# A change to a kernel

A Trainium2 kernel in Tile. Each change is traced through the code before it is run; then its result is given, and at the end why.

## The inputs

From the reference program:

~~~python
D_MODEL = 1024
BATCH = 1
SEQ = 512
DEPTH = 1
CTX_LEN = 256
GRID_W = 64
CONV_W = 1024
CONV_K = 31
LRU_W = 1024
LRU_HEADS = 16
LRU_HD = LRU_W // LRU_HEADS
LRU_CONV_K = 4
LRU_PAD = ((LRU_CONV_K - 1) // 2, LRU_CONV_K // 2)
LRU_C = 8.0
FFN_W = 2560
FFN_K = 3
N_MOD = 6
EPS = 1e-6
IN_W = 2 * CONV_W + 2 * LRU_W + 2 * D_MODEL
SPLIT_IN = (2 * CONV_W, 2 * CONV_W + LRU_W, 2 * CONV_W + 2 * LRU_W)
kernel_name = 'hybrid_conformer_rglru_prefix_dit'
_drawn_inputs = setup_inputs
def setup_inputs(seed: int = 0) -> dict:
    key = jax.random.key(seed)
    ks = jax.random.split(key, 32)
    def nrm(k, shape, scale):
        return jax.random.normal(k, shape, jnp.float32) * scale
    def gain(k, shape):
        return 1.0 + 0.05 * jax.random.normal(k, shape, jnp.float32)
    u = jax.random.uniform(ks[21], (DEPTH, 2, LRU_W), jnp.float32, minval=0.9, maxval=0.999)
    a = u ** (1.0 / LRU_C)
    lam = jnp.log(a) - jnp.log1p(-a)
    return {
        'x': nrm(ks[0], (BATCH, SEQ, D_MODEL), 1.0),
        'c': nrm(ks[1], (BATCH, D_MODEL), 1.0),
        'ctx': nrm(ks[2], (BATCH, CTX_LEN, D_MODEL), 1.0),
        'c_ctx': nrm(ks[3], (D_MODEL,), 1.0),
        'w_ada': nrm(ks[4], (DEPTH, D_MODEL, N_MOD * D_MODEL), 0.5 * D_MODEL ** -0.5),
        'b_ada': nrm(ks[5], (DEPTH, N_MOD * D_MODEL), 0.02),
        'g_pre_mix': gain(ks[6], (DEPTH, D_MODEL)),
        'g_post_mix': gain(ks[7], (DEPTH, D_MODEL)),
        'g_pre_ffn': gain(ks[8], (DEPTH, D_MODEL)),
        'g_post_ffn': gain(ks[9], (DEPTH, D_MODEL)),
        'w_in': nrm(ks[10], (DEPTH, D_MODEL, IN_W), D_MODEL ** -0.5),
        'dw_conv': nrm(ks[11], (DEPTH, CONV_K, CONV_W), CONV_K ** -0.5),
        'ln_conv_g': gain(ks[12], (DEPTH, CONV_W)),
        'ln_conv_b': nrm(ks[13], (DEPTH, CONV_W), 0.02),
        'w_proj_conv': nrm(ks[14], (DEPTH, CONV_W, D_MODEL), CONV_W ** -0.5),
        'lru_conv_w': nrm(ks[15], (DEPTH, LRU_CONV_K, LRU_W), LRU_CONV_K ** -0.5),
        'lru_conv_b': nrm(ks[16], (DEPTH, LRU_W), 0.02),
        'w_rgate': nrm(ks[17], (DEPTH, 2, LRU_HEADS, LRU_HD, LRU_HD), LRU_HD ** -0.5),
        'b_rgate': nrm(ks[18], (DEPTH, 2, LRU_W), 0.02),
        'w_igate': nrm(ks[19], (DEPTH, 2, LRU_HEADS, LRU_HD, LRU_HD), LRU_HD ** -0.5),
        'b_igate': nrm(ks[20], (DEPTH, 2, LRU_W), 0.02),
        'lru_lambda': lam,
        'w_proj_lru': nrm(ks[22], (DEPTH, LRU_W, D_MODEL), LRU_W ** -0.5),
        'w_out': nrm(ks[23], (DEPTH, D_MODEL, D_MODEL), D_MODEL ** -0.5),
        'w_up': nrm(ks[24], (DEPTH, D_MODEL, 2 * FFN_W), D_MODEL ** -0.5),
        'dw_ffn': nrm(ks[25], (DEPTH, FFN_K, FFN_K, 2 * FFN_W), 1.0 / FFN_K),
        'w_down': nrm(ks[26], (DEPTH, FFN_W, D_MODEL), FFN_W ** -0.5),
    }
def setup_inputs(seed=0):
    import zlib
    import numpy as np
    out = dict(_drawn_inputs(seed))
    spreads = {}
    factors = {'g_pre_mix': 3.248,
     'g_post_mix': 3.648,
     'g_pre_ffn': 2.975,
     'g_post_ffn': 3.782,
     'ln_conv_g': 24.687,
     'ln_conv_b': 59.267,
     'lru_conv_b': 2.753,
     'b_rgate': 26.615,
     'b_igate': 23.385}
    for name, (base, spread) in spreads.items():
        noise = np.random.default_rng([zlib.crc32(name.encode()), seed]).standard_normal(out[name].shape)
        drawn = base * np.exp(spread * noise) if base else spread * noise
        out[name] = __import__('jax').numpy.asarray(drawn.astype(out[name].dtype))
    for name, factor in factors.items():
        out[name] = (out[name] * factor).astype(out[name].dtype)
    return out
~~~

## The kernel

This version passes the check below. Parts that the changes do not touch are left out, as marked.

~~~python
from contextlib import ExitStack
import concourse.bass as bass
import concourse.tile as tile
from concourse import mybir
from concourse._compat import with_exitstack
from concourse.masks import make_identity
F32 = mybir.dt.float32
F32R = mybir.dt.float32r
AF = mybir.ActivationFunctionType
ALU = mybir.AluOpType
PSUM = bass.MemoryType.PSUM
D = 1024
NB = 8
T = 512
TC = 256
TA = T + TC
FW = 20
# ... lines 18 to 24 stand in the diff
_n = 0
for _name, _w in _COLS:
    _OFF[_name] = (_n, _w)
# ... lines 28 to 34 stand in the diff
    es.enter_context(tc.manual_schedule())
    const = es.enter_context(tc.tile_pool(name="const", bufs=1))
    ring = es.enter_context(tc.tile_pool(name="ring", bufs=1))
    tmp = es.enter_context(tc.tile_pool(name="tmp", bufs=4))
    st = es.enter_context(tc.tile_pool(name="st", bufs=4))
    pa = es.enter_context(tc.tile_pool(name="pa", bufs=1))
    pd = es.enter_context(tc.tile_pool(name="pd", bufs=1))
    es_g = ExitStack()
    pg = es_g.enter_context(tc.tile_pool(name="pg", bufs=1))
    ps_cv = es.enter_context(tc.tile_pool(name="ps_cv", bufs=2, space=PSUM))
    ps_mm = es.enter_context(tc.tile_pool(name="ps_mm", bufs=2, space=PSUM))
    P = const.tile([128, NP], F32, name="P")
    nc.sync.dma_start(out=P, in_=par)
    def col(name, i=0, n=None):
        o, w = _OFF[name]
        return P[:, o + i:o + (w if n is None else i + n)]
    idn = const.tile([128, 128], F32, name="idn")
    make_identity(nc, idn)
    ones = const.tile([128, 128], F32, name="ones")
# ... lines 54 to 58 left out
    def mm2(name):
        return ps_mm.tile([128, 1024], F32, tag="mm2", name=name)
    def mm1(name):
        return ps_mm.tile([128, 512], F32, tag="mm1", name=name)
    turn = [0]
    def mm_any(name):
        turn[0] += 1
        return mm1(name) if turn[0] % 2 else mm2(name)[:, 0:512]
    def cv_tile(name):
        return ps_cv.tile([128, 512], F32, tag="cv", name=name)
    def t_tile(name):
        return tmp.tile([128, 512], F32, tag="t", name=name)
    seq, index, raws, ready, pos = [], {}, {}, {}, {"dma": 0, "cvt": 0}
    def queue(key, src, shape, dst=None, raw=False):
        index[key] = len(seq)
        seq.append((src, shape, dst, raw))
    def dma_to(i):
        while pos["dma"] < min(len(seq), i + 1):
            n = pos["dma"]
            src, shape, _, _ = seq[n]
            if n < 5:
                raws[n] = pq.tile([128] + shape, F32, tag="wa", bufs=10, name="raw")
            else:
                raws[n] = ring.tile([128] + shape, F32, tag="raw", bufs=3, name="raw")
            nc.sync.dma_start(out=raws[n], in_=src)
            pos["dma"] += 1
    def cvt_to(i):
        while pos["cvt"] < min(len(seq), i + 1):
            n = pos["cvt"]
            dma_to(n)
            _, shape, dst, raw = seq[n]
            if raw:
                ready[n] = raws.pop(n)
            else:
                if dst is None:
                    hl = (ring.tile([128] + shape, F32R, tag="whi", bufs=4, name="whi"),
                          ring.tile([128] + shape, F32R, tag="wlo", bufs=4, name="wlo"))
                else:
                    hl = dst()
                t = raws.pop(n)
                S.activation(out=flat(hl[0]), in_=flat(t), func=AF.Copy)
                G.tensor_sub(flat(hl[1]), flat(t), flat(hl[0]))
                ready[n] = hl
            pos["cvt"] += 1
    def W(key, look=2, ahead=2):
        i = index[key]
        cvt_to(i + look)
        dma_to(i + look + ahead)
        return ready[i]
    def mm3(o, lh, ll, rh, rl, first, last):
        PE.matmul(o, lh, rh, start=first, stop=False)
        PE.matmul(o, lh, rl, start=False, stop=False)
        PE.matmul(o, ll, rh, start=False, stop=last)
    def split(src, hi, lo, eng=None):
        S.activation(out=hi, in_=src, func=AF.Copy)
        (eng or V).tensor_sub(lo, src, hi)
    def block(ps, w, rh, rl, ks=range(NB)):
        hi, lo = w
        for k in ks:
            mm3(ps, hi[:, k, :], lo[:, k, :], rh[:, k, :], rl[:, k, :], k == 0, k == NB - 1)
    def rstd_of(ss, name):
        sd = st.tile([128, 1], F32, tag="sd", name="sd" + name)
        S.activation(out=sd, in_=ss, func=AF.Sqrt, scale=1.0 / D, bias=EPS)
        r = st.tile([128, 1], F32, tag="rs", name="rs" + name)
        V.reciprocal(r, sd)
        return r
    es_r = ExitStack()
    ph = es_r.enter_context(tc.tile_pool(name="ph", bufs=1, side="right", reuse_waits="tile"))
    es_q = ExitStack()
    pq = es_q.enter_context(tc.tile_pool(name="pq", bufs=1, side="right", reuse_waits="tile"))
    xs = pg.tile([128, 4, D], F32, tag="g", name="xs")
    xnT = pd.tile([128, NB, T], F32, tag="d", name="xnT")
    Ahi = pa.tile([128, NB, T], F32R, name="Ahi")
    Alo = pa.tile([128, NB, T], F32R, name="Alo")
    chi = ph.tile([128, NB, TC], F32R, name="chi")
    clo = ph.tile([128, NB, TC], F32R, name="clo")
    xcT = pq.tile([128, NB, TC], F32, name="xcT")
# ... lines 136 to 146 stand in the diff
        if b + 1 < NB:
            queue(("g", b + 1), win[9 + b], wb)
# ... lines 149 to 166 stand in the diff
        queue(("wo", k), wout[128 * k:128 * k + 128, :], [D], lambda k=k: wo_dst(k))
    for i in range(FW):
        for s in range(2):
            queue(("up", i, s), wup[i + FW * (1 - s)], wb, (lambda s=s: up_dst(s)) if i == 2 else None)
        if i == 3 or i >= 4 and i % 2 == 0:
            j = 0 if i == 3 else (i - 2) // 2
            queue(("dn", j), wdn[0, j], [2, 512])
    queue(("dn", 9), wdn[0, 9], [2, 512])
    def norm_a(src_rows, slot, junk):
        nc.sync.dma_start(out=slot, in_=src_rows)
        ss = st.tile([128, 1], F32, tag="ss", name="ss")
        S.activation(out=junk, in_=slot, func=AF.Square, accum_out=ss)
        r = rstd_of(ss, "x")
        V.tensor_scalar(out=slot, in0=slot, scalar1=r, scalar2=None, op0=ALU.mult)
    def norm_b(slot, dst):
        for h in range(2):
            ps = cv_tile("tp_ps")
            for k in range(4):
                PE.transpose(ps[:, 128 * k:128 * k + 128], slot[:, 512 * h + 128 * k:512 * h + 128 * k + 128], idn)
            V.tensor_copy(dst[:, 4 * h:4 * h + 4, :], ps.rearrange("p (k t) -> p k t", k=4))
    sT = const.tile([128, NB, 32], F32, name="sT")
# ... lines 188 to 193 stand in the diff
        if t:
            norm_b(xs[:, t - 1, :], xnT[:, :, 128 * t - 128:128 * t])
    adl = const.tile([128, 48], F32, name="adl")
    adc = const.tile([128, 16], F32, name="adc")
    gsl = const.tile([128, 8], F32, name="gsl")
    gsc = const.tile([128, 8], F32, name="gsc")
    wq = {}
    def ada_load(q):
        for k2 in range(4):
            wq[q, k2] = pq.tile([128, 2, 512], F32, tag="wa", bufs=10, name="wa")
            nc.sync.dma_start(out=wq[q, k2], in_=wadq[q, :, 2 * k2:2 * k2 + 2, :])
    adp = {}
    def ada_mm(q):
        adp[q] = big = cv_tile("ada_ps")
        acc = big[:, 0:128]
# ... lines 209 to 214 left out
        adp[q] = big, t_tile("R")
        V.tensor_copy(adp[q][1][:, 0:128], acc)
    def ada_h(q):
        big, R = adp[q]
        tp = big[:, 128:256]
        PE.transpose(tp, R[:, 0:128], idn)
        tv = tp.rearrange("p (m j v) -> p m j v", m=2, j=2)
        for v, dst, gs in ((0, adl, gsl), (1, adc, gsc)):
            V.tensor_add(dst[:, 0:16].rearrange("p (m b) -> p m b", m=2)[:, :, 2 * q:2 * q + 2], tv[:, :, :, v],
                         col("b_ada", 0, 16).rearrange("p (m b) -> p m b", m=2)[:, :, 2 * q:2 * q + 2])
            V.scalar_tensor_tensor(out=gs[:, 2 * q:2 * q + 2], in0=dst[:, 8 + 2 * q:10 + 2 * q], scalar=1.0,
                                   in1=col("g_pre_mix", 2 * q, 2), op0=ALU.add, op1=ALU.mult)
            if v == 0:
                hs = []
                for k in (2 * q, 2 * q + 1):
                    h = t_tile("h")
                    V.tensor_scalar(out=h, in0=xnT[:, k, :], scalar1=gsl[:, k:k + 1], scalar2=adl[:, k:k + 1],
                                    op0=ALU.mult, op1=ALU.add)
# ... lines 233 to 238 stand in the diff
    n_glu = [0]
    def gate_act(ps):
        t = t_tile("tg")
        S.activation(out=t, in_=ps, func=AF.Tanh, scale=0.5)
        return t
    def gate_mul(t, ps, dst):
        V.scalar_tensor_tensor(out=dst, in0=t, scalar=1.0, in1=ps, op0=ALU.add, op1=ALU.mult)
    def glu_mul(t, ps, b):
        gate_mul(t, ps, glu[:, b, 15:15 + T])
        n_glu[0] = b + 1
    psA, psC = mm2("xr_ps"), mm2("vg_ps")
    psB = [mm1("g_ps"), mm1("v_ps")]
    first = [(("xr", 0), psA[:, 0:512]), (("g", 0), psB[0]), (("v", 0), psB[1]),
             (("g", 1), psC[:, 512:1024]), (("v", 1), psC[:, 0:512])]
    def firsts(bl, qs):
        for q in qs:
            for n in bl:
                key, ps = first[n]
                block(ps, ready[index[key]], Ahi, Alo, (2 * q, 2 * q + 1))
    ada_load(0)
    dma_to(1)
    ada_load(1)
    dma_to(4)
    ada_load(2)
    ada_load(3)
    dma_to(7)
    cvt_to(1)
    ada_mm(0)
# ... lines 267 to 298 stand in the diff
    firsts((0, 1), (1,))
    ada_mm(2)
    firsts((2,), (1,))
# ... lines 302 to 334 stand in the diff
            while n_glu[0] < b0 + 2:
                yield False
            cv = {}
            for b in (b0, b0 + 1):
                cv[b] = cv_tile("cv31")
                V.tensor_scalar(out=cv[b], in0=glu[:, b, 15:15 + T], scalar1=col("dw31", 31 * b + 15, 1), scalar2=None,
                                op0=ALU.mult)
                yield True
            for k in [i for i in range(1, 31) if i != 15] + [0]:
                for b in (b0, b0 + 1):
                    V.scalar_tensor_tensor(out=cv[b] if k else glu[:, b, 0:T], in0=glu[:, b, k:k + T],
                                           scalar=col("dw31", 31 * b + k, 1), in1=cv[b], op0=ALU.mult, op1=ALU.add)
                    yield True
            if b0 == 2:
                lacc[0] = st.tile([128, T], F32, tag="lnacc", bufs=1, name="lnsum")
# ... lines 350 to 358 left out
    def fill(n):
        for _ in range(n):
            if not next(filler, False):
                return
    xcs, lru = {}, {}
    def xr_post(b, ps):
        pad = xrp[b % 2]
        S.activation(out=pad[:, 1:1 + T], in_=ps[:, 0:T], func=AF.Copy)
        S.activation(out=pad[:, 515:515 + TC], in_=ps[:, T:TA], func=AF.Copy)
        lw = [col("lru_w", 4 * b + k, 1) for k in range(4)]
        xw = pl.tile([128, 770], F32, tag="xw", bufs=1, name="xw")
        S.activation(out=xw, in_=pad[:, 0:770], func=AF.Identity, scale=lw[0], bias=col("lru_b", b, 1))
# ... lines 371 to 374 left out
        V.scalar_tensor_tensor(out=xc[:, 0:T], in0=pad[:, 3:3 + T], scalar=lw[3], in1=xw[:, 0:T],
                               op0=ALU.mult, op1=ALU.add)
        V.scalar_tensor_tensor(out=xc[:, T:TA], in0=pad[:, 517:517 + TC], scalar=lw[3], in1=xw[:, 514:770],
                               op0=ALU.mult, op1=ALU.add)
        xcs[b] = xc
    def xc_split(b):
        xh = pl.tile([128, TA], F32R, tag="xh", bufs=1, name="xh")
        xl = pl.tile([128, TA], F32R, tag="xl", bufs=1, name="xl")
        split(xcs[b], xh, xl, G)
        xcs[b] = (xcs[b], xh, xl)
    def gates(b, d):
        _, xh, xl = xcs[b]
        gh, gl = ready[index["gate", b]]
        for q in range(2):
            ps = mm2("gate_ps")
            for a0, a1 in ((0, T), (T, TA)):
                mm3(ps[:, a0:a1], gh[:, 2 * d + q, :], gl[:, 2 * d + q, :], xh[:, a0:a1], xl[:, a0:a1], True, True)
            lru[b, d, q] = ps
    def gates_act(b, d):
# ... lines 394 to 400 stand in the diff
        S.activation(out=a, in_=tr, func=AF.Exp, scale=nshalf[:, i:i + 1], bias=nshalf[:, i:i + 1])
        S.activation(out=tr, in_=tr, func=AF.Tanh, scale=shalf[:, i:i + 1], bias=shalf[:, i:i + 1])
        e2 = pl.tile([128, TA], F32, tag="e2", name="e2")
        G.tensor_mul(e2, a, a)
        lru[b, d] = (a, e2)
    def gates_dve(b, d):
        tr, ti = lru[b, d, 0], lru[b, d, 1]
        a, e2 = lru[b, d]
        V.scalar_tensor_tensor(out=ti, in0=ti, scalar=1.0, in1=xcs[b][0], op0=ALU.add, op1=ALU.mult)
        fill(1)
        V.scalar_tensor_tensor(out=e2, in0=e2, scalar=1.0, in1=tr, op0=ALU.add, op1=ALU.mult)
    def scans_act(b):
        for d in range(2):
            e2 = lru[b, d][1]
            S.activation(out=e2, in_=e2, func=AF.Sqrt, scale=0.25)
    def scans(b):
        u = []
        for d in range(2):
            (V, G)[d].tensor_mul(lru[b, d, 1], lru[b, d, 1], lru[b, d][1])
            u.append(lru[b, d, 1])
        av = [lru[b, d][0] for d in range(2)]
        hf, hb = lru[b, 0, 0], lru[b, 1, 0]
        V.tensor_tensor_scan(hf[:, T:TA], av[0][:, T:TA], u[0][:, T:TA], 0.0, ALU.mult, ALU.add)
        V.tensor_tensor_scan(rec[:, b, :], av[0][:, 0:T], u[0][:, 0:T], hf[:, TA - 1:TA], ALU.mult, ALU.add)
        V.tensor_tensor_scan(hb[:, TA - 1::-1], av[1][:, TA - 1::-1], u[1][:, TA - 1::-1], 0.0, ALU.mult, ALU.add)
# ... lines 426 to 432 stand in the diff
        S.activation(out=t, in_=gts[b], func=AF.Gelu_apprx_tanh)
        gts[b] = t
    def gt_post(b):
# ... lines 436 to 442 stand in the diff
    for b in range(1, NB):
        w = W(("xr", b))
        if b == 1:
            ps = ps1
        else:
            ps = mm2("xr_ps")
            block(ps[:, 0:T], w, Ahi, Alo)
        if b >= 2:
            scans_act(b - 2)
        block(ps[:, T:TA], w, chi, clo)
        if pend is not None:
            glu_mul(*pend)
            pend = None
        if b >= 2:
# ... lines 457 to 466 stand in the diff
        else:
            gt_block(0)
        gates(b - 1, 1)
        gates_dve(b - 1, 0)
        gates_act(b - 1, 1)
        xc_split(b)
        fill(2)
        if b + 1 < NB:
            psv = mm1("v_ps")
            block(psv, W(("v", b + 1)), Ahi, Alo)
            pend = (tg, psv, b + 1)
        else:
# ... lines 479 to 499 stand in the diff
    pw1 = es_o.enter_context(tc.tile_pool(name="pw1", bufs=1, side="right", reuse_waits="tile"))
    es_s = ExitStack()
    prs = es_s.enter_context(tc.tile_pool(name="prs", bufs=1, side="right", reuse_waits="tile"))
# ... lines 503 to 511 stand in the diff
        fill(5)
    gt_act(6)
    gt_post(6)
    yb = None
    for b in range(NB):
        psg, ps = mm_any("gb_ps"), mm_any("yb_ps")
        block(psg, W(("gb", b)), Ahi, Alo)
        if b == 0:
            gt_act(NB - 1)
            gt_post(NB - 1)
            yb = pd.tile([128, NB, T], F32, tag="d", name="yb")
        fill(7)
        t = gate_act(psg)
# ... lines 525 to 580 stand in the diff
    sa = psa.tile([128, NB, T], F32, name="sa")
    sq2 = [None, None]
    def ga_block(b):
# ... lines 584 to 592 stand in the diff
        u = glu[:, b, 0:T]
        V.tensor_sub(u, u, mean)
        if b == 0:
            t = st.tile([128, T], F32, tag="lnacc", bufs=1, name="lnsq")
        else:
            t = ggb[:, 0:T] if b == 1 else t_tile("sq")
        S.activation(out=t, in_=u, func=AF.Square)
        if b < 2:
            sq2[b] = t
        elif b % 2:
# ... lines 603 to 611 stand in the diff
    rl = st.tile([128, T], F32, tag="lnacc", bufs=1, name="lnrstd")
    S.activation(out=rl, in_=var, func=AF.Sqrt, bias=EPS)
# ... lines 614 to 620 stand in the diff
        S.activation(out=u, in_=u, func=AF.Silu, scale=col("ln_g", b, 1), bias=col("ln_b", b, 1))
# ... lines 622 to 646 stand in the diff
            return (pw1.tile([128, D], F32R, tag=f"wo{k}h", name=f"wo{k}h"),
                    pw1.tile([128, D], F32R, tag=f"wo{k}l", name=f"wo{k}l"))
        if k < 5:
            return wog[:, 2 * k - 6, :], wog[:, 2 * k - 5, :]
        if k < 6:
            return (ring.tile([128, D], F32R, tag="whi", bufs=4, name="whi"),
                    ring.tile([128, D], F32R, tag="wlo", bufs=4, name="wlo"))
        return pw2.tile([128, D], F32R, name=f"wo{k}h"), pw2.tile([128, D], F32R, name=f"wo{k}l")
    def up_dst(s):
        return (wog[:, 2 * s, :].rearrange("p (a b) -> p a b", a=NB),
                wog[:, 2 * s + 1, :].rearrange("p (a b) -> p a b", a=NB))
    def ya_post(b, ps):
        t = t_tile("mm")
        V.scalar_tensor_tensor(out=t, in0=sa[:, b, :], scalar=1.0, in1=ps, op0=ALU.add, op1=ALU.mult)
        V.tensor_add(t, t, yb[:, b, :])
        split(t, Ahi[:, b, :], Alo[:, b, :])
# ... lines 663 to 677 stand in the diff
    def proj(t):
        sl = slice(128 * t, 128 * t + 128)
        ps = mm2("y_ps")
        for k in range(NB):
            wh, wl = ready[index["wo", k]]
            for n in range(2):
                ns = slice(512 * n, 512 * n + 512)
                mm3(ps[:, ns], Ahi[:, k, sl], Alo[:, k, sl], wh[:, ns], wl[:, ns], k == 0, k == NB - 1)
        return ps
    def norm2(t, ps):
        jk = px.tile([128, D], F32, tag="jk", bufs=1, name="jk")
        xw = px.tile([128, D], F32, tag="xw", name="xw2")
        ss = st.tile([128, 1], F32, tag="ss", name="ssy")
        S.activation(out=jk, in_=ps, func=AF.Square, scale=0.5, accum_out=ss)
        V.scalar_tensor_tensor(out=xw, in0=ps, scalar=0.5, in1=ggb, op0=ALU.mult, op1=ALU.mult)
        r = rstd_of(ss, "y")
        V.scalar_tensor_tensor(out=x2[:, t, :], in0=xw, scalar=r, in1=x2[:, t, :], op0=ALU.mult, op1=ALU.add)
        ss = st.tile([128, 1], F32, tag="ss", name="ssx2")
        S.activation(out=jk, in_=x2[:, t, :], func=AF.Square, accum_out=ss)
        r = rstd_of(ss, "h")
        V.tensor_scalar(out=xw, in0=x2[:, t, :], scalar1=r, scalar2=None, op0=ALU.mult)
        xns[t] = xw
    def h2(t):
        sl = slice(128 * t, 128 * t + 128)
        for h in range(2):
            hf = px.tile([128, 4, 128], F32, tag="hf", name="hf")
            tp = cv_tile("h2_ps")
            for k in range(4):
                PE.transpose(tp[:, 128 * k:128 * k + 128], xns[t][:, 512 * h + 128 * k:512 * h + 128 * k + 128], idn)
            for k in range(4):
                b = 4 * h + k
                if h:
                    S.activation(out=hf[:, k, :], in_=tp[:, 128 * k:128 * k + 128], func=AF.Identity,
                                 scale=gs2[:, b:b + 1], bias=adl[:, 24 + b:25 + b])
                else:
                    V.tensor_scalar(out=hf[:, k, :], in0=tp[:, 128 * k:128 * k + 128], scalar1=gs2[:, b:b + 1],
                                    scalar2=adl[:, 24 + b:25 + b], op0=ALU.mult, op1=ALU.add)
            hv.append((hf, 4 * h, sl))
        for hf, k, sl in hv:
# ... lines 717 to 744 stand in the diff
            ups[i, s] = mm1("up_ps") if i == 0 else ps[:, 512 * s:512 * s + 512]
            block(ups[i, s][:, 0:256], W(("up", i, s), 3 - s if i < 1 else 1), Ahi[:, :, lo_t], Alo[:, :, lo_t])
    es_2.close()
    es_o.close()
    pz = es.enter_context(tc.tile_pool(name="pz", bufs=1, side="right", reuse_waits="tile"))
    zall = pz.tile([128, 4, GH + 2, GW + 2], F32, tag="z", name="zall")
    G.memset(zall, 0.0)
    zp = [zall[:, i] for i in range(4)]
    def down(i, w, dst, tbs, first, last):
        hi, lo = w
        for t in tbs:
            sl = slice(128 * t, 128 * t + 128)
            mm3(dst[t], ach[:, i, sl], acl[:, i, sl], hi[:, i % 2, :], lo[:, i % 2, :], first, last)
# ... lines 758 to 760 left out
    def up_post(i, s, ps):
        z = zp[(2 * i + s) % 4]
        S.activation(out=z[:, 1:1 + GH, 1:1 + GW], in_=ps.rearrange("p (r c) -> p r c", c=GW), func=AF.Copy)
        c = pz.tile([128, GH, GW], F32, tag="cc", bufs=2, name="cc")
        S.activation(out=c, in_=ps.rearrange("p (r c) -> p r c", c=GW), func=AF.Copy,
                     scale=col("dw9", 9 * (i + FW * (1 - s)) + 4, 1))
        zz[i, s], cc[i, s] = z, c
    def act_silu(i):
        S.activation(out=fo[i, 0], in_=fo[i, 0], func=AF.Silu)
    def act_mul(i):
        V.tensor_mul(fo[i, 0], fo[i, 0], fo[i, 1])
        S.activation(out=ach[:, i, :], in_=fo[i, 0], func=AF.Copy)
# ... lines 773 to 794 left out
    pact = es.enter_context(tc.tile_pool(name="pact", bufs=1, side="right", reuse_waits="tile"))
# ... lines 796 to 820 left out
    down1(FW - 1)
    w2 = pz.tile([128, 4, 512], F32R, tag="z", name="w2")
    def w2_dst(j):
        if 2 <= j <= 5:
            o = 2 * (j - 2)
            return Ahi[:, o:o + 2, :], Alo[:, o:o + 2, :]
# ... lines 827 to 832 stand in the diff
    def final(t):
        ss = st.tile([128, 2], F32, tag="ss2", name="ssf")
        for n, ps in enumerate((dn[t], d2[t])):
            jk = t_tile("jk")
            S.activation(out=jk, in_=ps, func=AF.Square, accum_out=ss[:, n:n + 1])
        s1 = st.tile([128, 1], F32, tag="ss", name="ssum")
        V.tensor_add(s1, ss[:, 0:1], ss[:, 1:2])
        r = rstd_of(s1, "f")
        for n, ps in enumerate((dn[t], d2[t])):
            ns = slice(512 * n, 512 * n + 512)
            o = t_tile("o")
            V.scalar_tensor_tensor(out=o, in0=ps, scalar=r, in1=ggb2[:, ns], op0=ALU.mult, op1=ALU.mult)
# ... lines 845 to 860 stand in the diff
    def vec(a):
        return a.reshape(-1, 128).T
    def taps(a):
        k = a.shape[0]
        return a.reshape(k, -1, 128).transpose(2, 1, 0).reshape(128, -1)
# ... lines 866 to 872 stand in the diff
           "dw9": taps(g["dw_ffn"][0].reshape(9, -1))}
    par = np.concatenate([src[n] for n, _ in _COLS], axis=1)
# ... lines 875 to 882 stand in the diff
            for h in range(16):
# ... lines 884 to 890 stand in the diff
_OUTS = [((T, D), "float32")]
def kernel(**inputs):
    import numpy as _np
    import concourse.bacc as _bacc
    import concourse.tile as _tile
    from concourse import mybir as _mybir
# ... lines 897 to 899 left out
    for name, a in _layout(inputs).items():
        arrays[f"in_{name}_dram"] = a
        args.append(nc.dram_tensor(f"in_{name}_dram", a.shape, _mybir.dt.from_np(a.dtype), kind="ExternalInput").ap())
    for i, (shape, dtype) in enumerate(_OUTS):
        dt = _mybir.dt.from_np(_np.dtype(dtype))
        args.append(nc.dram_tensor(f"out_{i}_dram", shape, dt, kind="ExternalOutput").ap())
# ... lines 906 to 909 left out
~~~

## The check

Each version is built for the chip and then run in the instruction-level simulator with its race detector on. The run must end, and the outputs must be finite and agree with the reference within bounds. A version can fail by a data race, a semaphore race, a deadlock, NaN or inf, wrong values, a read of memory that it has not written, or a refusal by the build. The simulator fills memory that was never written with NaN and refuses most reads of bytes that still belong to an earlier tile. Tile gives a tile its slot at its first write; tiles of one tag take their slots in the order in which the code first writes them, while other ready work may be reordered; a deadlock over slots is found when the kernel is built.

## Change 1, to the kernel above

~~~diff
--- before.py
+++ after.py
@@ -18,7 +18,7 @@
 GW = 64
 GH = T // GW
 EPS = 1e-6
-_COLS = [("b_ada", 48), ("g_pre_mix", 8), ("g_pre_ffn", 8),
+_COLS = [("b_ada", 48), ("g_pre_mix", 8), ("g_post_mix", 8), ("g_pre_ffn", 8), ("g_post_ffn", 8),
          ("ln_g", 8), ("ln_b", 8), ("lru_b", 8), ("b_r", 16), ("b_i", 16), ("lam", 16), ("c", 8), ("c_ctx", 8),
          ("lru_w", 32), ("dw31", 248), ("dw9", 360)]
 _OFF = {}
@@ -28,7 +28,7 @@
     _n += _w
 NP = _n
 @with_exitstack
-def backbone_kernel(es: ExitStack, tc: tile.TileContext, x, ctxt, par, rows, wadq, wada, win, wgate, wpc, wpl, wout,
+def backbone_kernel(es: ExitStack, tc: tile.TileContext, x, ctxt, par, wadq, wada, win, wgate, wpc, wpl, wout,
                     wup, wdn, out):
     nc = tc.nc
     V, S, G, PE = nc.vector, nc.scalar, nc.gpsimd, nc.tensor
@@ -136,11 +136,11 @@
     w0h = ph.tile([128, NB, 128], F32R, name="w0h")
     w0l = ph.tile([128, NB, 128], F32R, name="w0l")
     wb = [NB, 128]
-    queue(("xr", 0), win[16], wb)
+    queue(("xr", 0), win[16], wb, lambda: (w0h, w0l))
     queue(("g", 0), win[8], wb)
     queue(("v", 0), win[0], wb)
     queue(("g", 1), win[9], wb)
-    queue(("v", 1), win[1], wb, lambda: (w0h, w0l))
+    queue(("v", 1), win[1], wb)
     for b in range(1, NB):
         queue(("xr", b), win[16 + b], wb)
         queue(("gate", b - 1), wgate[b - 1], [4, 128])
@@ -149,18 +149,16 @@
             queue(("v", b + 1), win[1 + b], wb)
     for b in range(NB):
         queue(("gt", b), win[24 + b], wb)
-        if b == 2:
+        if b == 1:
             queue(("gate", 7), wgate[7], [4, 128])
     for b in range(NB):
         queue(("gb", b), win[40 + b], wb)
         queue(("yb", b), wpl[b], wb)
-    ada_n = [(m, k) for m in (2, 4, 3, 5) for k in range(NB)]
     for b in range(NB):
         queue(("ga", b), win[32 + b], wb)
     for b in range(NB):
         queue(("ya", b), wpc[b], wb)
-        for m, k in ada_n[16 + b:17 + b]:
-            queue(("wa", m, k), wada[m - 2, :, k, :], [D], raw=True)
+        queue(("wa", 3, b), wada[1, :, b, :], [D], raw=True)
         if 1 < b:
             queue(("wo", b - 2), wout[128 * b - 256:128 * b - 128, :], [D], lambda b=b: wo_dst(b - 2))
     for k in (6, 7):
@@ -188,6 +186,11 @@
     G.memset(sT, 0.0)
     for v, nm in ((0, "c"), (1, "c_ctx")):
         S.activation(out=sT[:, :, v:v + 1], in_=col(nm).unsqueeze(2), func=AF.Silu)
+    xrp = []
+    for i in range(2):
+        t = ph.tile([128, 773], F32, name=f"xrp{i}")
+        G.memset(t, 0.0)
+        xrp.append(t)
     for t in range(5):
         if t < 4:
             norm_a(x[128 * t:128 * t + 128, :], xs[:, t, :], flat(Alo[:, 2 * t:2 * t + 2, :]))
@@ -233,6 +236,35 @@
                     hs.append(h)
                 for k, h in zip((2 * q, 2 * q + 1), hs):
                     split(h, Ahi[:, k, :], Alo[:, k, :])
+    def ada_step(k, w, acc):
+        s = sT[:, k, 0:1]
+        if k == 0:
+            V.tensor_scalar(out=acc, in0=w, scalar1=s, scalar2=None, op0=ALU.mult)
+        else:
+            V.scalar_tensor_tensor(out=acc, in0=w, scalar=s, in1=acc, op0=ALU.mult, op1=ALU.add)
+    def ada_cols(m, acc, big=None):
+        big = cv_tile("ada_cp") if big is None else big
+        for j in range(4):
+            PE.matmul(big[32 * j:32 * j + 32, 0:256], ones[:, 0:32], acc[:, 256 * j:256 * j + 256], start=True, stop=True)
+        R = t_tile("R2")
+        V.tensor_copy(R[:, 0:256], big[:, 0:256])
+        tp = big[:, 256:512]
+        for q in range(2):
+            PE.transpose(tp[:, 128 * q:128 * q + 128], R[:, 128 * q:128 * q + 128], idn)
+        V.tensor_add(adl[:, 8 * m:8 * m + 8].rearrange("p (j q) -> p j q", q=2),
+                     tp.rearrange("p (q j v) -> p j q v", q=2, j=4)[:, :, :, 0],
+                     col("b_ada", 8 * m, 8).rearrange("p (j q) -> p j q", q=2))
+    def ada_rows(m, gain, dst, big=None):
+        cl = adl[:, 8 * m:8 * m + 8]
+        V.tensor_mul(cl, cl, col(gain))
+        for n in range(2):
+            dg = t_tile("dg")
+            for j in range(4):
+                V.tensor_scalar(out=dg[:, 128 * j:128 * j + 128], in0=idn, scalar1=cl[:, 4 * n + j:4 * n + j + 1],
+                                scalar2=None, op0=ALU.mult)
+            ps = cv_tile("row_ps") if big is None else big
+            PE.matmul(ps, ones, dg, start=True, stop=True)
+            S.activation(out=dst[:, 512 * n:512 * n + 512], in_=ps, func=AF.Copy)
     glu = pg.tile([128, NB, T + 30], F32, tag="g", name="glu")
     G.memset(glu[:, :, 0:15], 0.0)
     G.memset(glu[:, :, T + 15:T + 30], 0.0)
@@ -267,32 +299,6 @@
     ada_h(0)
     firsts((0, 1), (0,))
     cvt_to(4)
-    sp = t_tile("sp")
-    e, w, z2, y = (sp[:, 16 * i:16 * i + 16] for i in range(4))
-    shalf = const.tile([128, 16], F32, name="shalf")
-    nshalf = const.tile([128, 16], F32, name="nshalf")
-    lam = col("lam")
-    S.activation(out=e, in_=lam, func=AF.Abs)
-    S.activation(out=e, in_=e, func=AF.Exp, scale=-1.0)
-    V.tensor_scalar(out=w, in0=e, scalar1=2.0, scalar2=None, op0=ALU.add)
-    V.reciprocal(w, w)
-    V.tensor_mul(w, w, e)
-    V.tensor_mul(z2, w, w)
-    terms = [1.0 / (2 * i + 1) for i in range(9)]
-    V.tensor_scalar(out=y, in0=z2, scalar1=terms[8], scalar2=terms[7], op0=ALU.mult, op1=ALU.add)
-    for i in range(6, -1, -1):
-        V.tensor_mul(y, y, z2)
-        V.tensor_scalar(out=y, in0=y, scalar1=terms[i], scalar2=None, op0=ALU.add)
-    V.tensor_mul(y, y, w)
-    V.tensor_scalar(out=e, in0=lam, scalar1=-1.0, scalar2=0.0, op0=ALU.mult, op1=ALU.max)
-    V.scalar_tensor_tensor(out=y, in0=y, scalar=2.0, in1=e, op0=ALU.mult, op1=ALU.add)
-    V.tensor_scalar(out=shalf, in0=y, scalar1=4.0, scalar2=None, op0=ALU.mult)
-    V.tensor_scalar(out=nshalf, in0=y, scalar1=-4.0, scalar2=None, op0=ALU.mult)
-    hbr = const.tile([128, 16], F32, name="hbr")
-    hbi = const.tile([128, 16], F32, name="hbi")
-    V.tensor_scalar(out=hbr, in0=col("b_r"), scalar1=0.5, scalar2=None, op0=ALU.mult)
-    V.tensor_scalar(out=hbi, in0=col("b_i"), scalar1=0.5, scalar2=None, op0=ALU.mult)
-    V.tensor_scalar(out=col("dw31"), in0=col("dw31"), scalar1=0.5, scalar2=None, op0=ALU.mult)
     ada_mm(1)
     ada_h(1)
     firsts((2, 3, 4), (0,))
@@ -302,33 +308,61 @@
     ada_h(2)
     firsts((3, 4), (1,))
     ada_mm(3)
-    firsts((0, 1), (2,))
-    ada_h(3)
     xc_tok = [pq.tile([128, D], F32, tag="wa", bufs=10, name="xc_tok") for _ in range(2)]
     for t in range(2):
         norm_a(ctxt[128 * t:128 * t + 128, :], xc_tok[t], flat(clo[:, 4 * t:4 * t + 4, :]))
-    firsts((2, 3, 4), (2,))
-    firsts(range(5), (3,))
-    tb, tcc = gate_act(psB[0]), gate_act(psC[:, 512:1024])
-    glu_mul(tb, psB[1], 0)
-    glu_mul(tcc, psC[:, 0:512], 1)
+    firsts((0, 1), (2,))
+    ada_h(3)
     for t in range(2):
         norm_b(xc_tok[t], xcT[:, :, 128 * t:128 * t + 128])
-    ps1 = mm2("xr_ps")
-    block(ps1[:, 0:T], W(("xr", 1), 0, 2), Ahi, Alo)
+    firsts((2, 3, 4), (2,))
     for k in range(0, NB, 2):
         h = t_tile("h").rearrange("p (a t) -> p a t", a=2)
         for a in range(2):
             V.tensor_scalar(out=h[:, a, :], in0=xcT[:, k + a, :], scalar1=gsc[:, k + a:k + a + 1],
                             scalar2=adc[:, k + a:k + a + 1], op0=ALU.mult, op1=ALU.add)
         split(h, chi[:, k:k + 2, :], clo[:, k:k + 2, :])
+    wa = [pq.tile([128, D], F32, tag="wa", bufs=10, name="wa2") for _ in range(NB)]
+    for k in range(NB):
+        nc.sync.dma_start(out=wa[k], in_=wada[0, :, k, :])
+    firsts((1, 2, 0, 3, 4), (3,))
+    cvt_to(6)
+    shalf = const.tile([128, 16], F32, name="shalf")
+    nshalf = const.tile([128, 16], F32, name="nshalf")
+    y = const.tile([128, 16], F32, name="y")
+    lam, e, w, z2 = col("lam"), P[:, _OFF["c"][0]:_OFF["c"][0] + 16], nshalf, shalf
+    S.activation(out=e, in_=lam, func=AF.Abs)
+    S.activation(out=e, in_=e, func=AF.Exp, scale=-1.0)
+    G.tensor_scalar(out=w, in0=e, scalar1=2.0, scalar2=None, op0=ALU.add)
+    V.reciprocal(w, w)
+    G.tensor_mul(w, w, e)
+    G.tensor_mul(z2, w, w)
+    terms = [1.0 / (2 * i + 1) for i in range(9)]
+    G.tensor_scalar(out=y, in0=z2, scalar1=terms[8], scalar2=terms[7], op0=ALU.mult, op1=ALU.add)
+    for i in range(6, -1, -1):
+        G.tensor_mul(y, y, z2)
+        G.tensor_scalar(out=y, in0=y, scalar1=terms[i], scalar2=None, op0=ALU.add)
+    G.tensor_mul(y, y, w)
+    G.tensor_scalar(out=e, in0=lam, scalar1=-0.5, scalar2=0.0, op0=ALU.mult, op1=ALU.max)
+    G.tensor_add(y, y, e)
+    G.tensor_scalar(out=shalf, in0=y, scalar1=8.0, scalar2=None, op0=ALU.mult)
+    G.tensor_scalar(out=nshalf, in0=y, scalar1=-8.0, scalar2=None, op0=ALU.mult)
+    hb = P[:, _OFF["b_r"][0]:_OFF["b_r"][0] + 32]
+    V.tensor_scalar(out=hb, in0=hb, scalar1=0.5, scalar2=None, op0=ALU.mult)
+    V.tensor_scalar(out=col("dw31"), in0=col("dw31"), scalar1=0.5, scalar2=None, op0=ALU.mult)
+    tb, tcc = gate_act(psB[0]), gate_act(psC[:, 512:1024])
+    block(psA[:, T:TA], ready[0], chi, clo)
+    for k in range(3):
+        ada_step(k, wa[k], wa[0])
+    glu_mul(tb, psB[1], 0)
+    glu_mul(tcc, psC[:, 0:512], 1)
+    ps1 = mm2("xr_ps")
+    block(ps1[:, 0:T], W(("xr", 1), 1, 2), Ahi, Alo)
+    for k in range(3, NB):
+        ada_step(k, wa[k], wa[0])
+    ada_cols(2, wa[0])
     es_q.close()
     pl = es_r.enter_context(tc.tile_pool(name="pl", bufs=2, side="right", reuse_waits="tile"))
-    xrp = []
-    for i in range(2):
-        t = ph.tile([128, 773], F32, name=f"xrp{i}")
-        G.memset(t, 0.0)
-        xrp.append(t)
     lacc = [None]
     def conv31():
         for b0 in range(0, NB, 2):
@@ -394,7 +428,7 @@
         i = 8 * d + b
         for q in range(2):
             t = pl.tile([128, TA], F32, tag=f"tg{q}", name=f"tg{q}")
-            S.activation(out=t, in_=lru[b, d, q][:, 0:TA], func=AF.Tanh, scale=0.5, bias=(hbr, hbi)[q][:, i:i + 1])
+            S.activation(out=t, in_=lru[b, d, q][:, 0:TA], func=AF.Tanh, scale=0.5, bias=hb[:, 16 * q + i:16 * q + i + 1])
             lru[b, d, q] = t
         tr, ti = lru[b, d, 0], lru[b, d, 1]
         a = pl.tile([128, TA], F32, tag="a", name="a")
@@ -426,7 +460,7 @@
         G.tensor_add(rec[:, b, :], rec[:, b, :], hb[:, 0:T])
     gts = {}
     def gt_block(b):
-        gts[b] = mm1("gt_ps") if b < 4 else mm_any("gt_ps")
+        gts[b] = mm2("gt_ps")[:, 0:512] if b in (4, 5) else mm1("gt_ps")
         block(gts[b], W(("gt", b)), Ahi, Alo)
     def gt_act(b):
         t = t_tile("ge")
@@ -436,7 +470,6 @@
         t = gts[b]
         V.tensor_mul(t, t, rec[:, b, :])
         split(t, rgh[:, b, :], rgl[:, b, :], G)
-    block(psA[:, T:TA], W(("xr", 0), 5, 2), chi, clo)
     xr_post(0, psA)
     xc_split(0)
     pend = None
@@ -457,10 +490,15 @@
             scans(b - 2)
         fill(4)
         W(("gate", b - 1))
+        if b == 1:
+            psg = mm1("g_ps")
+            block(psg, W(("g", 2)), Ahi, Alo)
         gates(b - 1, 0)
         xr_post(b, ps)
         gates_act(b - 1, 0)
-        if b + 1 < NB:
+        if b == 1:
+            tg = gate_act(psg)
+        elif b + 1 < NB:
             psg = mm1("g_ps")
             block(psg, W(("g", b + 1)), Ahi, Alo)
             tg = gate_act(psg)
@@ -479,21 +517,25 @@
             gt_block(1)
         gates_dve(b - 1, 1)
         fill(4)
+    W(("gate", 7), 2)
     scans_act(NB - 2)
     gt_act(0)
     gt_act(1)
+    gates(7, 0)
     scans(NB - 2)
     gt_block(2)
+    gates_act(7, 0)
     fill(2)
-    W(("gate", 7))
-    gates(7, 0)
-    gates_act(7, 0)
+    gates(7, 1)
     gt_block(3)
-    gates(7, 1)
     gates_act(7, 1)
     gates_dve(7, 0)
+    gt_act(2)
+    gt_act(3)
+    gt_block(4)
     gates_dve(7, 1)
     scans_act(7)
+    gt_block(5)
     scans(7)
     es_r.close()
     es_o = ExitStack()
@@ -503,9 +545,9 @@
     psa = es_s.enter_context(tc.tile_pool(name="psa", bufs=1, side="right", reuse_waits="tile"))
     rgh = prs.tile([128, NB, T], F32R, tag="h", name="rgh")
     rgl = prs.tile([128, NB, T], F32R, tag="l", name="rgl")
-    gt_post(0)
-    gt_post(1)
-    for b in range(4, NB):
+    for b in range(4):
+        gt_post(b)
+    for b in (6, 7):
         gt_block(b)
         gt_act(b - 2)
         gt_post(b - 2)
@@ -525,56 +567,6 @@
         block(ps, W(("yb", b)), rgh, rgl)
         gate_mul(t, ps, yb[:, b, :])
         fill(7)
-    fill(1000)
-    acc, fin = {}, {}
-    def ada_step(i, pool=None):
-        m, k = ada_n[i]
-        w = ready.pop(index["wa", m, k])
-        s = sT[:, k, 0:1]
-        for n in range(2):
-            wn = w[:, 512 * n:512 * n + 512]
-            if k == 0:
-                acc[n] = pool.tile([128, 512], F32, tag=f"acc{n}", bufs=1, name="acc") if pool else cv_tile("ada_acc")
-                V.tensor_scalar(out=acc[n], in0=wn, scalar1=s, scalar2=None, op0=ALU.mult)
-            else:
-                if k == NB - 1:
-                    fin[m, n] = t_tile("ada_fin")
-                V.scalar_tensor_tensor(out=fin[m, n] if k == NB - 1 else acc[n], in0=wn, scalar=s, in1=acc[n],
-                                       op0=ALU.mult, op1=ALU.add)
-    def ada_rows(m, dst):
-        i = 0 if m == 2 else 2
-        for n in range(2):
-            ns = slice(512 * n, 512 * n + 512)
-            ps = cv_tile("ada_row")
-            PE.matmul(ps, ones, fin[m, n], start=True, stop=True)
-            t = t_tile("ada_b")
-            nc.sync.dma_start(out=t, in_=rows[i, ns].partition_broadcast(128))
-            V.tensor_add(dst[:, ns], ps, t)
-            t = t_tile("ada_g")
-            nc.sync.dma_start(out=t, in_=rows[i + 1, ns].partition_broadcast(128))
-            V.tensor_mul(dst[:, ns], dst[:, ns], t)
-    def ada_cols(m):
-        big = cv_tile("ada_cp")
-        for j in range(4):
-            PE.matmul(big[32 * j:32 * j + 32, 0:256], ones[:, 0:32],
-                      fin[m, j // 2][:, 256 * (j % 2):256 * (j % 2) + 256], start=True, stop=True)
-        R = t_tile("R2")
-        V.tensor_copy(R[:, 0:256], big[:, 0:256])
-        tp = big[:, 256:512]
-        for q in range(2):
-            PE.transpose(tp[:, 128 * q:128 * q + 128], R[:, 128 * q:128 * q + 128], idn)
-        V.tensor_add(adl[:, 8 * m:8 * m + 8].rearrange("p (j q) -> p j q", q=2),
-                     tp.rearrange("p (q j v) -> p j q v", q=2, j=4)[:, :, :, 0],
-                     col("b_ada", 8 * m, 8).rearrange("p (j q) -> p j q", q=2))
-    def ada_dma(i):
-        m, k = ada_n[i]
-        if m == 5:
-            t = px.tile([128, D], F32, tag="wa", name="wa")
-        else:
-            t = pw1.tile([128, D], F32, tag=f"wo{i % 6 // 2}{'hl'[i % 2]}", name="wa")
-        nc.sync.dma_start(out=t, in_=wada[m - 2, :, k, :])
-        index["wa", m, k] = ("wa", i)
-        ready["wa", i] = t
     gs2 = const.tile([128, 8], F32, name="gs2")
     ggb = pw1.tile([128, D], F32, name="ggb")
     ggb2 = const.tile([128, D], F32, name="ggb2")
@@ -584,9 +576,18 @@
         ps = mm_any("ga_ps")
         block(ps, W(("ga", b)), Ahi, Alo)
         S.activation(out=sa[:, b, :], in_=ps, func=AF.Tanh, scale=0.5)
-    for i in range(6):
-        ada_dma(i)
-    ga_block(0)
+    was = {}
+    def ada_dma(k):
+        n = k if k < 6 else k - 5
+        was[k] = pw1.tile([128, D], F32, tag=f"wo{n // 2}{'hl'[n % 2]}", name="wa")
+        nc.sync.dma_start(out=was[k], in_=wada[2, :, k, :])
+    for b in range(3):
+        ga_block(b)
+        fill(7)
+    fill(1000)
+    cvt_to(index["ga", 5])
+    for k in range(6):
+        ada_dma(k)
     mean = cv_tile("mean")
     PE.matmul(mean, mones, lacc[0], start=True, stop=True)
     for b in range(NB):
@@ -603,9 +604,8 @@
             G.tensor_add(sq2[1], sq2[1], t)
         else:
             V.tensor_add(sq2[0], sq2[0], t)
-        if b == 3:
-            ga_block(1)
-    ga_block(2)
+    ga_block(3)
+    ga_block(4)
     var = cv_tile("var")
     for i in range(2):
         PE.matmul(var, mones, sq2[i], start=i == 0, stop=i == 1)
@@ -614,7 +614,7 @@
     V.reciprocal(rl, rl)
     slh = prs.tile([128, NB, T], F32R, tag="h", name="slh")
     sll = prs.tile([128, NB, T], F32R, tag="l", name="sll")
-    n_ada = 0
+    ga_block(5)
     for b in range(NB):
         u = glu[:, b, 0:T]
         V.tensor_mul(u, u, rl)
@@ -622,25 +622,15 @@
         if b:
             u = glu[:, b - 1, 0:T]
             split(u, slh[:, b - 1, :], sll[:, b - 1, :])
-        if b in (3, 7):
-            ga_block(3 + b // 4)
-            for _ in range(2):
-                ada_step(n_ada)
-                n_ada += 1
-                ada_dma(n_ada + 5)
+        if b == 3:
+            ga_block(6)
     u = glu[:, NB - 1, 0:T]
     split(u, slh[:, NB - 1, :], sll[:, NB - 1, :])
-    for b in (5, 6, 7):
-        ga_block(b)
-        for _ in range(4):
-            ada_step(n_ada)
-            n_ada += 1
-            if n_ada + 5 < 16:
-                ada_dma(n_ada + 5)
-            if n_ada == 8:
-                ada_rows(2, ggb)
-    ada_cols(4)
-    V.scalar_tensor_tensor(out=gs2, in0=adl[:, 32:40], scalar=1.0, in1=col("g_pre_ffn"), op0=ALU.add, op1=ALU.mult)
+    ga_block(7)
+    for k in range(NB):
+        ada_step(k, was[k], was[0])
+        if 0 < k < 3:
+            ada_dma(k + 5)
     wog = pg.tile([128, 4, D], F32R, tag="g", name="wog")
     def wo_dst(k):
         if k < 3:
@@ -663,15 +653,18 @@
     for b in range(NB):
         ps = mm_any("ya_ps")
         block(ps, W(("ya", b), 4 if b < 6 else 5 if b < 7 else 1, 1), slh, sll)
-        ada_step(n_ada)
-        n_ada += 1
+        if b == 0:
+            ada_cols(4, was[0])
         ya_post(b, ps)
-    ada_cols(3)
+        ada_step(b, ready.pop(index["wa", 3, b]), ggb)
+    V.scalar_tensor_tensor(out=gs2, in0=adl[:, 32:40], scalar=1.0, in1=col("g_pre_ffn"), op0=ALU.add, op1=ALU.mult)
     es_s.close()
     es_2 = ExitStack()
     pw2 = es_2.enter_context(tc.tile_pool(name="pw2", bufs=1, side="right", reuse_waits="tile"))
     px = es_2.enter_context(tc.tile_pool(name="px", bufs=2, side="right", reuse_waits="tile"))
     cvt_to(index["wo", 7])
+    ada_cols(3, ggb)
+    ada_rows(2, "g_post_mix", ggb)
     x2 = pd.tile([128, 4, D], F32, tag="d", name="x2")
     nc.sync.dma_start(out=x2, in_=x.rearrange("(t p) d -> p t d", p=128))
     xns = {}
@@ -717,28 +710,18 @@
             split(hf, Ahi[:, k:k + 4, sl], Alo[:, k:k + 4, sl])
         hv.clear()
     hv = []
-    n_ada = 24
-    ada_dma(24)
-    ada_dma(25)
     for t in range(4):
         ps = proj(t)
         if t:
             cvt_to(index["up", 0, 0] + t - 1)
             dma_to(index["up", 0, 0] + t + 2)
         norm2(t, ps)
-        for _ in range(2):
-            ada_step(n_ada, px)
-            n_ada += 1
-            if n_ada + 1 < 32:
-                ada_dma(n_ada + 1)
         if t:
             h2(t - 1)
     ups = {}
     lo_t, hi_t = slice(0, 256), slice(256, 512)
     for i in range(3):
         ps = None if i == 0 else mm2("up_ps")
-        if i == 1:
-            ada_rows(5, ggb2)
         if i == 2:
             h2(3)
         for s in range(2):
@@ -827,6 +810,8 @@
         return w2[:, 0:2, :], w2[:, 2:4, :]
     for j in range(10):
         queue(("d2", j), wdn[1, j], [2, 512], (lambda j=j: w2_dst(j)) if 2 <= j <= 6 else None)
+        if j < NB:
+            queue(("wa", 5, j), wada[3, :, j, :], [D], raw=True)
     for j in range(2):
         queue(("d2", j + 10), wdn[1, j], [2, 512])
     d2 = [mm1("d2a") for _ in range(2)] + [cv_tile("d2b") for _ in range(2)]
@@ -845,16 +830,23 @@
             V.tensor_add(o, o, x2[:, t, ns])
             nc.sync.dma_start(out=out[128 * t:128 * t + 128, ns], in_=o)
     for j in range(10):
-        w = W(("d2", j), 3)
+        w = W(("d2", j), 4)
+        if j < NB:
+            ada_step(j, ready.pop(index["wa", 5, j]), ggb2)
         for i in (2 * j, 2 * j + 1):
             down(i, w, d2, range(3), i == 0, i == FW - 1)
-    cvt_to(len(seq))
+    cvt_to(index["d2", 10])
+    ada_cols(5, ggb2, d2[3])
+    ada_rows(5, "g_post_ffn", ggb2, d2[3])
     order = list(range(2, 12))
     for n, j in enumerate(order):
         for i in (2 * j % FW, 2 * j % FW + 1):
-            down(i, ready[index["d2", j]], d2, (3,), n == 0 and i % 2 == 0, n == 9 and i % 2 == 1)
-    for t in range(4):
-        final(t)
+            down(i, W(("d2", j), 0, 0), d2, (3,), n == 0 and i % 2 == 0, n == 9 and i % 2 == 1)
+        if n < 3:
+            final(n)
+        if n == 6:
+            cvt_to(index["d2", 11])
+    final(3)
 def _layout(inp):
     import numpy as np
     g = {k: np.asarray(v) for k, v in inp.items()}
@@ -866,7 +858,8 @@
     def blocks(w):
         n = w.shape[1] // 128
         return w.reshape(NB, 128, n, 128).transpose(2, 1, 0, 3)
-    src = {"b_ada": vec(g["b_ada"][0]), "g_pre_mix": vec(g["g_pre_mix"][0]), "g_pre_ffn": vec(g["g_pre_ffn"][0]), "ln_g": vec(g["ln_conv_g"][0]),
+    src = {"b_ada": vec(g["b_ada"][0]), "g_pre_mix": vec(g["g_pre_mix"][0]), "g_post_mix": vec(g["g_post_mix"][0]),
+           "g_pre_ffn": vec(g["g_pre_ffn"][0]), "g_post_ffn": vec(g["g_post_ffn"][0]), "ln_g": vec(g["ln_conv_g"][0]),
            "ln_b": vec(g["ln_conv_b"][0]), "lru_b": vec(g["lru_conv_b"][0]), "b_r": vec(g["b_rgate"][0].reshape(-1)),
            "b_i": vec(g["b_igate"][0].reshape(-1)), "lam": vec(g["lru_lambda"][0].reshape(-1)), "c": vec(g["c"][0]),
            "c_ctx": vec(g["c_ctx"]), "lru_w": taps(g["lru_conv_w"][0]), "dw31": taps(g["dw_conv"][0]),
@@ -875,8 +868,6 @@
     a6 = g["w_ada"][0].reshape(NB, 128, 6, 4, 2, 128)
     wadq = a6[:, :, 0:2].transpose(3, 1, 0, 2, 4, 5).reshape(4, 128, NB, 512)
     wada = g["w_ada"][0].reshape(NB, 128, 6, D).transpose(2, 1, 0, 3)[2:]
-    b6 = g["b_ada"][0].reshape(6, D)
-    rows = np.stack([b6[2], g["g_post_mix"][0], b6[5], g["g_post_ffn"][0]])
     wg = np.zeros((8, 128, 4, 128), a6.dtype)
     for q, w in enumerate((g["w_rgate"][0], g["w_igate"][0])):
         for d in range(2):
@@ -884,7 +875,7 @@
                 o = 64 * (h % 2)
                 wg[h // 2, o:o + 64, 2 * d + q, o:o + 64] = w[d, h]
     wdn = g["w_down"][0].reshape(10, 2, 128, 2, 512).transpose(3, 0, 2, 1, 4)
-    res = {"x": g["x"][0], "ctxt": g["ctx"][0], "par": par, "rows": rows, "wadq": wadq, "wada": wada,
+    res = {"x": g["x"][0], "ctxt": g["ctx"][0], "par": par, "wadq": wadq, "wada": wada,
            "win": blocks(g["w_in"][0]), "wgate": wg, "wpc": blocks(g["w_proj_conv"][0]),
            "wpl": blocks(g["w_proj_lru"][0]), "wout": g["w_out"][0], "wup": blocks(g["w_up"][0]), "wdn": wdn}
     return {k: np.ascontiguousarray(v) for k, v in res.items()}
~~~

### Trace

1. The hunks in order.
- `_COLS` gains `g_post_mix` and `g_post_ffn` (P +16 columns). The argument `rows` goes.
- `("xr", 0)` converts into `w0h/w0l` and `("v", 1)` into the ring. `("gate", 7)` is queued after gt 1.
- `("wa", 3, b)` is a raw entry at the same place as before.
- `xrp` moves up.
- New `ada_step/ada_cols/ada_rows`, whose accumulators are `wa[0]`, `was[0]`, `ggb`, `ggb2`.
- The lambda series moves and works in P, `shalf`, `nshalf`, `y`. `hb` replaces `hbr/hbi`.
- Eight `wa2` tiles go into pq tag "wa". psA's context half moves earlier.
- gt blocks 4 and 5 use mm2. The tail of the LRU phase is reordered.
- The ga blocks are reordered. Modulation 4 goes through pw1 tags, modulation 3 through `ggb`.
- Modulation 5 moves to the end: `("wa", 5, j)` between the d2 entries, look 4, then `ada_cols(5, ggb2, d2[3])` and `ada_rows(..., d2[3])` before the order loop. `final(n)` moves inside that loop.

2. Const space: P +64 bytes and `y` +64, against `hbr` and `hbi` at 64 each. The net is zero.

3. Does the lambda series read its own scratch too late? `e` is the c and c_ctx columns, which the Silu into `sT` read earlier. `w` is `nshalf` and `z2` is `shalf`; both are last read before `shalf` and `nshalf` get their results. The value is 8*(y + max(-0.5 lam, 0)) = 4*(2y + max(-lam, 0)), equal to the old one. `b_r` and `b_i` are adjacent, so `hb[:, 16 * q + i]` is right. `hb` inside `scans` is local.

4. pq "wa", 10 slots: 4+2+4+3+4+4 = 21 tiles, then xc_tok (22, 23), then wa2 (24 to 31). The predecessors of wa2 are wq tiles last read by `ada_mm(2)` and `ada_mm(3)`, which come earlier. `ready[0]` is `w0h/w0l`, written by `cvt_to(1)`. Ring whi then holds entries 1 to 4; 5 and 6 follow after `firsts((1, 2, 0, 3, 4), (3,))`, the last readers. This closes.

5. Does the LRU tail run out of slots? `gt_act(0..3)` holds all four "t" slots until `gt_post(0..3)`; the printed lines between write no new "t" tile (the tail of conv31, reached by `fill(1)`, is left out). mm2: the `gates(7,1)` pair is read by `gates_act(7,1)`, then gt 4 and 5 take the two. mm1: gt 2 and 3 are read by their acts before gt 6 and 7. whi at `W(("gate", 7), 2)`: gt1, gate7, gt2, gt3, with gt0 already used. This closes.

6. Modulation 4: `ada_dma(6)` takes tag wo0l after `ada_step(1)`, `ada_dma(7)` takes wo1h after `ada_step(2)`. `was[0]` in wo0h is read by `ada_cols(4, ...)` at b = 0. wo0 is entry ya0+6, converted first at b = 1 (ya1+4). In the ya loop the raw ring holds at most wa_b, wa_{b+1} and one passing tile. This closes.

7. `ada_rows`: dg is idn scaled by the column, so the ones product gives `cl[c, 4n+j]` on every partition, the row wanted. `ggb` is read by `ada_cols(3, ggb)` before it is overwritten. The values agree.

8. Raw ring in the d2 stage: entries relative to d2_0 are d2_j = 2j for j ≤ 8, wa_j = 2j+1 for j ≤ 7, then d2_9 = 17, d2_10 = 18, d2_11 = 19; the length is 20. At j = 0, `W` loads up to entry 6, and d2_3 finds wa_0, wa_1, wa_2 in all three slots. Its DMA waits for `ada_step(0)` on V, which needs only wa_0. No cycle there.

9. Now whi in the same stage, 4 slots. j = 2 to 6 have their own destinations, so d2_0, d2_1 and d2_7 to d2_11 use the ring. At j = 7, 14+4 = 18: d2_7, d2_8, d2_9, d2_10 fill the four slots. At j = 8, `cvt_to(16 + 4)` gives min(20, 21) = 20, so d2_11 is converted too, as a fifth tile. Does a slot come free? The order loop runs j = 2 to 11 and reads d2_7 at n = 5, d2_8 at n = 6 and so on, so no one is released before n = 5. The later `if n == 6: cvt_to(index["d2", 11])` finds nothing left to do.

10. The kernel before the change has that fifth tile too (3 ahead from d2_8 is d2_11). There, between that conversion and n = 5, PE issues only `down` matmuls whose operands are already converted, so S could wait until PE came by. The change puts more between them. After the loop PE runs `ada_cols(5, ggb2, d2[3])` and `ada_rows(5, ..., d2[3])`. In `ada_rows`, n = 0 writes d2[3] by matmul and then `S.activation(out=dst[...], in_=ps, func=AF.Copy)` reads it; n = 1 writes the same d2[3], so PE must wait for that S read. The order loop's first `down` into d2[3] must wait for the second S read.

11. Following the waits: S has `S.activation(out=flat(hl[0]), ...)` of d2_11 ahead of both row copies. That conversion waits for d2_7's slot. The slot waits for PE at n = 5. PE stands at the second row matmul, which waits for the first row copy on S, behind the conversion. The Trainium skill's PSUM page says the ScalarE queue is strict FIFO, so once emitted in this order S cannot pass the blocked conversion. The cycle is closed and depends on no timing.

12. Could the row copy be emitted before the conversion? It is a different tag and ready work may be moved; but the kernel enters `tc.manual_schedule()`, which suggests that the written order on an engine is kept. This is the doubt that remains.

13. Weighing: values, spaces and first writes close. The one fault is the whi cycle of d2_11, d2_7 and the row copies through d2[3]. If order on S is the written one, it is certain, and a slot deadlock is found when the kernel is built. Forecast: a deadlock; were ready S work allowed past the conversion, the version would pass.

Verdict before the run: it deadlocks (chance of passing: 30 in 100).

### Result

The version deadlocked.

~~~text
DeadlockException: Deadlock detected!
Tile whi_6865 (needed by I-6867, InstActivation from kernel.py::99) is waiting for a slot of tag 'whi' (without tag= or offset=, a tile's tag is its name) of pool 'ring' (bufs=4); all of that tag's slots are held by whi_6782, whi_6809, whi_6836, whi_6840.
If the tiles on a line above must be live at the same time, raise bufs= for their tag or give some of them another tag.
  line 897, in kernel: with _tile.TileContext(nc) as tc:
~~~

## Trying a fix

Steps 9 to 11 found it: whi_6865 is the tile of d2_11 for I-6867, and whi_6782, whi_6809, whi_6836, whi_6840 are d2_7 to d2_10. Look 4 must stop at d2_10 from j = 8, leaving d2_11 to the printed call at n == 6.

~~~diff
--- before.py
+++ after.py
@@ -831,5 +831,5 @@
             nc.sync.dma_start(out=out[128 * t:128 * t + 128, ns], in_=o)
     for j in range(10):
-        w = W(("d2", j), 4)
+        w = W(("d2", j), 4 if j < 8 else 10 - j)
         if j < NB:
             ada_step(j, ready.pop(index["wa", 5, j]), ggb2)
~~~

At j = 8 and 9 the conversions stop at entry 16 + 2 = 17 + 1 = 18, d2_10. The row copies then precede d2_11 on ScalarE. Its conversion at n == 6 follows the reads of d2_7 at n = 5 and precedes its use at n = 9. Its raw load needs one of three raw slots, and all wa tiles are read by then. A value fault or race hidden by the failed build remains the main risk. Chance of passing: 85 in 100.

The patched version passed the check.

The run confirms that the capped look lets the kernel build and pass; the patched version was not run on a chip. The patch cures the fault for the check and gives up only d2_11's early conversion. "must stop" is too strong: a fifth slot for `whi` and `wlo` would also serve if space allows. "all wa tiles are read by then" is false: `dma_to` loads d2_11 at j = 7, before `ada_step(7)`; conversions free the slots.

## Why change 1 failed

A ring slot comes free here only after its tile's last read, so under `tc.manual_schedule()` a conversion must not wait for a slot whose reader stands behind later work of the same engine. The count of slots and their holders come from the code's `bufs=4` and the message; the wait of PE on ScalarE comes from steps 10 and 11.

The old kernel also took the fifth tile, at look 3, but had no ScalarE step between that conversion and the order loop for PE to wait on.

On a chip. The build stops while the instructions are being ordered, so no program exists and nothing reaches a chip.

The trace in hindsight. Steps 9 to 11 decided it and hold. Step 6 is inexact at b = 0: there `W` also loads wa_2 (entry 5, one ahead of look 4), so wa_0, wa_1 and wa_2 hold all three raw slots; it still closes, since `ada_step(0)` frees one before wo0 needs it. Step 12 rested on a guess about `tc.manual_schedule()`; the deadlock settles that the row copies were not placed ahead of the conversion. Step 5 set aside the left-out tail of conv31, and the pass of the patched version shows that it closes. The same pass bears out step 13: the values and spaces were right, and the cycle was the one fault the check met.

To carry over. When a change puts work between a look-ahead conversion and the reads that free its ring slot, or changes the queue that the look-ahead counts over, recount which entry each look-ahead converts. Then check that no conversion waits for a slot whose last reader waits, directly or through other engines, for work that stands behind that conversion on its own engine.
